# Two-layer transformer forward with windowed, gated linear and latent attention and MLP

A Trainium2 kernel in Tile, and a series of changes to it. Each change is traced through the code, then its result is given.

Each of the two layers normalises the activations, projects them, mostly into DRAM buffer `zs`, runs three kinds of attention, and closes with an output projection and a squared-ReLU MLP. Most matmul operands are split into high and low F32R parts by `copy` and `sub_l`, so that a product is summed from several matmuls in a PSUM bank. Python generators yield estimated costs, and `drive` uses them to interleave projection work (the filler) with attention work in code order. Tiles share slots by tag, and the framework derives semaphores and slot waits from the tiles' accesses. In the windowed branch `attention` runs score, transpose and value steps with a lag of three, and `ca_sample` handles the 128 sample positions from scores collected in `box["scs"]`.

## The inputs

The reference program's inputs, by name, type and shape:

~~~text
x_prompt: float32 [1, 1024, 1024]
x_sample: float32 [8, 16, 1024]
cache_mla_ckv: float32 [2, 8, 128, 128]
cache_mla_krope: float32 [2, 8, 128, 32]
state_gla: float32 [2, 8, 4, 64, 64]
cache_ca_k: float32 [2, 8, 128, 6, 64]
cache_ca_v: float32 [2, 8, 128, 6, 64]
norm1: float32 [2, 1024]
w_in: float32 [2, 1024, 2608]
mla_q_norm: float32 [2, 256]
mla_w_qup: float32 [2, 256, 576]
mla_kv_norm: float32 [2, 128]
mla_w_kvup: float32 [2, 128, 768]
gla_w_gate2: float32 [2, 16, 256]
gla_gate_bias: float32 [2, 256]
gla_out_norm: float32 [2, 256]
ca_rel_bias: float32 [2, 257, 6]
w_out: float32 [2, 1024, 1024]
norm2: float32 [2, 1024]
w_up: float32 [2, 1024, 4096]
w_down: float32 [2, 4096, 1024]
final_norm: float32 [1024]
~~~

## The kernel

This version passes the check below. Parts that the changes do not touch are left out, as marked.

~~~python
from contextlib import ExitStack
import numpy as np
import concourse.bass as bass
import concourse.tile as tile
from concourse import mybir
from concourse.masks import make_identity
F32 = mybir.dt.float32
F32R = mybir.dt.float32r
U32 = mybir.dt.uint32
AF = mybir.ActivationFunctionType
ALU = mybir.AluOpType
AX = mybir.AxisListType
P = 128
DEPTH = 2
NP_ = 1024
NS = 128
NT = NP_ + NS
G = 384
NG = NT // G
KD = 8
EPS = 1e-6
NEG = -1.0e30
N_STREAM = 8
LEVELS = (32, 16, 8, 4, 2, 1)
MLA_SCALE2 = 96.0
SM_N1, SM_N2, SM_QN, SM_KVN, SM_GN, SM_GB = 0, 8, 16, 18, 19, 21
SM_W = 23
C_QL, C_CKV, C_MIX, C_GQ, C_GK, C_GO, C_CQ, C_CK, C_CV, C_GV = 0, 2, 3, 4, 6, 8, 10, 13, 16, 19
N_CH = 21
def body(ctx, tc, t):
    nc = tc.nc
    cpool = ctx.enter_context(tc.tile_pool(name="const", bufs=1))
    hpool = ctx.enter_context(tc.tile_pool(name="h", bufs=48))
    ppool = ctx.enter_context(tc.tile_pool(name="piece", bufs=8))
    wpool = ctx.enter_context(tc.tile_pool(name="wts", bufs=3))
    small = ctx.enter_context(tc.tile_pool(name="small", bufs=4))
    V, S, T, GP = nc.vector, nc.scalar, nc.tensor, nc.gpsimd
    uid = [0]
    NOSYNC = mybir.DependencyInfo(mybir.DependencyClass.NoSync, mybir.DependencyReason.SCHED_ONLY)
    def nm(s):
        uid[0] += 1
        return f"{s}_{uid[0]}"
    def mm(*a, **k):
        i = T.matmul(*a, **k).ins
        if infill[0]:
            while len(fq) > thr[0]:
                fq.pop(0)
            if len(fq) >= thr[0]:
                tc.add_manual_dep(i, fq.pop(0), NOSYNC, reason="order")
            fq.append(i.name)
    infill, fq = [False], []
    SQ_POOL = ((5, 7), (2, 5, 7))
    thr = [20]
    TH = (20, 16, 20, 16)
    def tr(out, in_, idn):
        T.transpose(out, in_, idn)
    def load(dst, src):
        nc.sync.dma_start(dst, src)
    def store(dst, src):
        nc.sync.dma_start(dst, src)
    def open_pool(stack, s):
        return stack.enter_context(tc.tile_pool(name=nm(s), bufs=1, reuse_waits="tile"))
    def hpc(s, dt=F32R):
        return hpool.tile([P, G], dt, tag="h", name=nm(s))
    def hset(s):
        return [(hpc(s + "H"), hpc(s + "L")) for _ in range(NG)]
    def piece(s, shape=None, dt=F32):
        return ppool.tile(list(shape) if shape else [P, G], dt, tag="p", name=nm(s))
    pstack = ExitStack()
    pcur = {}
    def banks(**bufs):
        pstack.close()
        pcur.clear()
        pcur.update(pool=pstack.enter_context(tc.tile_pool(name=nm("psum"), bufs=1, space=bass.MemoryType.PSUM,
                                                           reuse_waits="tile")), **bufs)
    def bank(tag, s):
        return pcur["pool"].tile([P, 512], F32, tag=tag, name=nm(s), bufs=pcur[tag])
    banks(d=6, nm=2)
    def sm(s, w=1, bufs=12):
        return small.tile([P, w], F32, tag=f"sm{w}", name=nm(s), bufs=bufs)
    S.preload_act_table_set("natural_log_exp_and_others")
    ident = cpool.tile([P, P], F32, name="ident")
    make_identity(nc, ident)
    onec = cpool.tile([P, 1], F32, name="onec")
    V.memset(onec, 1.0)
    hsel = cpool.tile([P, 2], F32, name="hsel")
# ... lines 87 to 89 left out
    rope = cpool.tile([P, NT], F32, name="rope")
    lmask = cpool.tile([P, 6, 64], F32, name="lmask")
    smask = cpool.tile([P, N_STREAM], F32, name="smask")
    fnorm = cpool.tile([P, KD], F32, name="fnorm")
    rm = cpool.tile([P, G + P], F32, name="rm")
# ... lines 95 to 97 left out
    cqbd = cpool.tile([P, N_STREAM, 32], F32, name="cqbd")
    GP.memset(cqbd.rearrange("p s k -> p (s k)"), 0.0)
    def sub_l(eng, lo, src, h):
        eng.tensor_tensor(lo, src, h.bitcast(F32), ALU.subtract)
    wextra, wturn = [None], [0]
    def wsplit(src, shape, name, eng=None):
        raw = wpool.tile([P] + shape, F32, tag="wr", name=nm(name + "r"), bufs=2)
        nc.sync.dma_start(raw, src)
        wturn[0] += 1
        pool, n = (wextra[0], 1) if wextra[0] is not None and wturn[0] % 3 == 0 else (wpool, 2)
        h = pool.tile([P] + shape, F32R, tag="wh", name=nm(name + "h"), bufs=n)
        lo = pool.tile([P] + shape, F32R, tag="wl", name=nm(name + "l"), bufs=n)
        S.activation(h, raw, AF.Copy)
        sub_l(eng or V, lo, raw, h)
        return h, lo
    def copy(o, i, scale=1.0):
        S.activation(o, i, AF.Copy, scale=scale)
    def gsl(g):
        return slice(g * G, (g + 1) * G)
    def inv_rms(srcs, width, scale=1.0, heads=1, pool=SQ_POOL):
        pt = bank("nm" if "nm" in pcur else "tp", "ms")
        accs = {}
        for i, c in enumerate(srcs):
            q = ppool.tile([P, G], F32, tag="q", name=nm("sq"), bufs=4)
# ... lines 122 to 150 left out
    def norm_group(xs, gains, hs, g, pool=SQ_POOL):
        r = inv_rms([x[:, gsl(g)] for x in xs], 1024.0, pool=pool)
        for c in range(KD):
            hs[c].append((hpc("hH"), hpc("hL")))
            f = piece("hf")
            V.scalar_tensor_tensor(f, xs[c][:, gsl(g)], gains[:, c:c + 1], r, ALU.mult, ALU.mult)
            copy(hs[c][g][0], f)
            sub_l(V if c % 2 else GP, hs[c][g][1], f, hs[c][g][0])
    def new_h():
        return [[] for _ in range(KD)]
    def dense3():
        return [bank("d", "z")[:, :G] for _ in range(3)]
    def mm_step(outs, w, r, first, last_):
        for i, (wi, ri) in enumerate(((0, 0), (0, 1), (1, 0))):
            for g, o in outs:
                mm(o, w[wi], r[g][ri], start=first and i == 0, stop=last_ and i == 2)
    STEP = 3 * 3 * 163
    xstack = ExitStack()
    xpool = open_pool(xstack, "x")
    xs = [xpool.tile([P, NT], F32, name=nm("x")) for _ in range(KD)]
    smls = [cpool.tile([P, SM_W], F32, name=f"smalls{l}") for l in range(DEPTH)]
    first = (C_CQ, C_CK, C_CV)
    def load_first(l, i):
        return wsplit(t["w_in"][l, first[i]], [KD, P], f"win{first[i]}", GP if i == l == 0 else V)
# ... lines 175 to 190 left out
    for l in range(DEPTH):
# ... lines 192 to 196 left out
        emitted = set()
        def z_evac(ci, g, o):
            gs = gsl(g)
            z = piece("z")
# ... lines 201 to 230 left out
            if lo < gs.stop:
                if C_CK <= ci < C_CV:
                    store(t["o_ck"][l, ci - C_CK, :, lo - 512:gs.stop - 512], z[:, lo - gs.start:])
                if C_CV <= ci < C_GV:
                    store(t["o_cv"][l, ci - C_CV, :, lo - 512:gs.stop - 512], z[:, lo - gs.start:])
        def behind_norm(ws, put):
            for g in range(NG):
                for i, w in enumerate(ws):
                    o = bank("d", "z")[:, :G]
                    for k in range(KD):
                        mm_step([(g, o)], (w[0][:, k, :], w[1][:, k, :]), hs[k], k == 0, k == KD - 1)
                    put(i, g, o)
        qlat, qls = [], ([], [])
        order = (C_CQ + 1, C_CK + 1, C_CV + 1, C_CQ + 2, C_CK + 2, C_CV + 2, C_MIX, C_GQ, C_GK, C_GV, C_GO,
                 C_GQ + 1, C_GK + 1, C_GV + 1, C_GO + 1, C_CKV)
        def dense(o, w, r, n):
            for k in range(n):
                mm_step([(0, o)], (w[0][:, k, :], w[1][:, k, :]), [r(k)], k == 0, k == n - 1)
        weng = [GP]
        def in_filler():
            for ci in order:
                w = wsplit(t["w_in"][l, ci], [KD, P], f"win{ci}", weng[0])
                for g in range(NG):
                    o = bank("d", "z")[:, :G]
                    dense(o, w, lambda k: hs[k][g], KD)
                    z_evac(ci, g, o)
                    if g == NG - 1:
                        emitted.add(ci)
                    yield KD * STEP / 3
            ws = [wsplit(t["w_in"][l, C_QL + c], [KD, P], "winq", weng[0]) for c in range(2)]
            for g in range(NG):
                for c in range(2):
# ... lines 263 to 265 left out
                    yield KD * STEP / 3
                if g == 1 and 0 in done:
                    os1[0] = load_o(KOUT, 0)
            emitted.update((C_QL, C_QL + 1))
        hs = new_h()
        for g in range(NG):
            with tc.high_priority(offset=100):
                norm_group(xs, sml[:, SM_N1:SM_N1 + 8], hs, g, ((), ()) if l == g == 0 else SQ_POOL)
        if l > 0:
            for c in range(KD):
# ... lines 276 to 280 left out
        def first_put(i, g, o):
            z_evac(first[i], g, o)
# ... lines 283 to 288 left out
        def ensure(*cis):
            while any(c not in emitted for c in cis):
                next(filler[0])
        def drive(primary, pc, fc):
            pd = fd = 0.0
            while True:
                if filler[0] is not None and fd / fc < pd / pc:
                    try:
                        infill[0] = True
                        c = next(filler[0])
                        infill[0] = False
                        if c is not None:
                            fd += c
                            continue
                    except StopIteration:
                        infill[0] = False
                        filler[0] = None
                try:
# ... lines 307 to 310 left out
        def drain():
            if filler[0] is not None:
                for _ in filler[0]:
                    pass
            filler[0] = None
        def merge(*gens):
            gens = list(gens)
            while gens:
                for x in list(gens):
                    try:
                        yield next(x)
                    except StopIteration:
                        gens.remove(x)
        def attention(unit_iter, ap, wmax, ny, lag):
            state = {}
            def s_step(u, a):
                W = u.nk(a) * P
                halves = [(0, W)] if W <= 512 else [(0, W // 2), (W // 2, W)]
                sc = [bank("s", "s") for _ in halves]
                u.scores(a, sc, halves, W)
# ... lines 331 to 333 left out
                for x, (lo, hi) in enumerate(halves):
                    V.tensor_reduce(ng[:, x:x + 1], sc[x][:, :hi - lo], AX.X, ALU.max, negate=True)
                if n > 1:
                    V.tensor_tensor(ng[:, 0:1], ng[:, 0:1], ng[:, 1:2], ALU.min)
                pr = ap.tile([P, wmax], F32, tag="P", name=nm("P"), bufs=lag + 1)
                for x, (lo, hi) in enumerate(halves):
                    S.activation(pr[:, lo:hi], sc[x][:, :hi - lo], AF.Exp, bias=ng[:, 0:1], accum_out=ss[:, x:x + 1])
                if n > 1:
                    V.tensor_tensor(ss[:, 0:1], ss[:, 0:1], ss[:, 1:2], ALU.add)
                V.reciprocal(ss[:, 0:1], ss[:, 0:1])
                V.tensor_scalar(pr[:, :W], pr[:, :W], ss[:, 0:1], None, ALU.mult)
                return pr
            def t_step(u, a, pr):
                if a == 0:
# ... lines 348 to 350 left out
                    for x in range(0, n, 4):
                        u.pt.append([ap.tile([P, ny if x else 4, 256], F32R, tag=f"PT{x // 4}{y}", name=nm("PT"), bufs=1 if x else 2)
                                     for y in range(2)])
                    for aa in range(2):
                        for j in range(n):
                            if not (u.j0(aa) <= lo + j < u.j0(aa) + u.nk(aa)):
                                for q in u.pt[j // 4]:
                                    GP.memset(q[:, j % 4, aa * P:(aa + 1) * P].bitcast(F32), 0.0)
                base = u.j0(a) - u.jlo
                j = 0
                while j < u.nk(a):
                    x = (base + j) // 4
                    n = min(u.nk(a) - j, 4 * (x + 1) - (base + j))
# ... lines 364 to 366 left out
                    s0 = (base + j) % 4
                    hh, ll = (q[:, s0:s0 + n, a * P:(a + 1) * P] for q in u.pt[x])
                    tv = tp[:, :n * P].rearrange("p (j k) -> p j k", k=P)
                    copy(hh, tv)
                    sub_l(V, ll, tv, hh)
                    j += n
                    yield n * 109
            def pv_step(u):
                po = bank("pv", "pv")
                for w in range(2):
                    for j in range(u.nj):
                        mm(po[:, :256], u.v(u.jlo + j), u.pt[j // 4][w][:, j % 4, :],
                           start=(w == 0 and j == 0), stop=(w == 1 and j == u.nj - 1))
                hr, br = (slice(0, 64), slice(64, 128)) if u.h == 0 else (slice(64, 128), slice(0, 64))
                tm = piece("ob", [P, 256])
                copy(tm[hr], po[br, :256])
                if isinstance(u.npass, float):
                    tn = piece("ob", [P, 256])
                    copy(tn[hr], po[hr, :256])
                    GP.tensor_tensor(tm[hr], tn[hr], tm[hr], ALU.add)
                else:
                    V.tensor_tensor(tm[hr], po[hr, :256], tm[hr], ALU.add)
                store(osd[u.ochunk, hr, 256 * u.I:256 * u.I + 256], tm[hr])
                done.add(("pv", u.ochunk, u.h, u.I))
            todo = []
            pend = None
            for u in unit_iter:
                for a in range(2):
                    todo.append((u, a, s_step(u, a)))
                    yield u.nk(a) * P * u.npass / 2.4
                    if pend is not None:
                        pv_step(pend)
                        yield pend.nj * 218
                        pend = None
                    if len(todo) > lag:
                        yield from t_step(*todo[0])
                        if todo[0][1] == 1:
                            pend = todo[0][0]
                        todo.pop(0)
            while todo:
                if pend is not None:
                    pv_step(pend)
                    yield pend.nj * 218
                    pend = None
                yield from t_step(*todo[0])
                if todo[0][1] == 1:
                    pend = todo[0][0]
                todo.pop(0)
            pv_step(pend)
            yield pend.nj * 218
        def v_split(dst, src):
            sv = src.rearrange("p n (h d) -> p n h d", d=64)
            copy(dst[:, :, 0::3, :], sv)
            sub_l(V, dst[:, :, 1:3, :], sv, dst[:, :, 0::3, :])
        class CaUnit:
            npass = 2
            def __init__(u, pr, h, I):
                u.p, u.h, u.I, u.ochunk = pr, h, I, 5 + pr.p
            def j0(u, a):
                return max(0, 2 * u.I + a - 4)
            def nk(u, a):
                return 2 * u.I + a + 1 - u.j0(a)
            def scores(u, a, sc, halves, W):
                i = 2 * u.I + a
                qH, qL, kS = u.p.heads[u.h]
                qs, c0 = slice(i * P, (i + 1) * P), u.j0(a) * P
                for x, (lo, hi) in enumerate(halves):
                    hi = max(hi, 256)
                    ks = slice(c0 + lo, c0 + hi)
                    o = sc[x][:, :hi - lo]
                    mm(o, qH[:, qs], kS[:, ks], start=True, stop=False)
                    mm(o, qL[:, qs], kS[:, ks], start=False, stop=True)
            def mask(u, a, sc, W):
                i = 2 * u.I + a
                n = min(256, W)
                near = sc[0][:, W - n:W] if W <= 512 else sc[1][:, W // 2 - n:W // 2]
                V.tensor_tensor(near, near, u.p.nb[:, u.h, 256 - n:256], ALU.add)
                if i >= 4:
                    V.memset(sc[0][64:128, 0:64], NEG)
            def v(u, j):
                return u.p.v[j // 4][:, j % 4, 2 * u.h:2 * u.h + 2, :].rearrange("p a d -> p (a d)")
        b0 = cpool.tile([P, 6], F32, name=f"b0_{l}", tag="b0")
        sbias = cpool.tile([96, 144], F32, name=f"sbias_{l}", tag="sbias")
        class CaPair:
            pass
        def ca_setup(p, ap):
            ensure(C_CQ + p, C_CK + p, C_CV + p)
            c = CaPair()
            c.p, c.heads = p, {}
            c.nb = ap.tile([P, 2, 256], F32, tag="nb", name=nm("nb"), bufs=2)
            load(c.nb, t["nbias"][l][:, 2 * p:2 * p + 2, :])
            if p == 0:
                load(b0, t["bias0"][l])
                load(sbias, t["sbias"][l])
            V.tensor_tensor(c.nb, c.nb, b0[:, 2 * p:2 * p + 2, None].to_broadcast([P, 2, 256]), ALU.subtract)
            V.memset(c.nb[0:64, :, 192:256], NEG)
            c.kc = ap.tile([P, N_STREAM, 144], F32, tag="kc", name=nm("kc"))
            load(c.kc[:, :, 0:128], t["ca_kT"][l, p])
            return c
        def ca_head(c, h, ap):
            qH, qL, kS = (ap.tile([P, NP_], F32R, tag="hl", name=nm(n), bufs=6) for n in ("qH", "qL", "kS"))
            hr = slice(64 * h, 64 * h + 64)
            for g in range(NG):
                lo, hi = g * G, min(NP_, (g + 1) * G)
                w = hi - lo
                for ci in (C_CQ, C_CK):
                    f = piece("cf")
                    for y in range(2):
                        load(f[64 * y:64 * y + 64], zs[ci + c.p, hr, gsl(g)])
                    if ci == C_CQ:
                        copy(qH[:, lo:hi], f[:, 0:w])
                        sub_l(GP, qL[:, lo:hi], f[:, 0:w], qH[:, lo:hi])
                        if g == 2:
                            GP.tensor_copy(cqbd[hr, :, 16 * h:16 * h + 16],
                                           f[hr, 256:384].rearrange("p (s i) -> p s i", i=16))
                    else:
                        copy(kS[:, lo:hi], f[:, 0:w])
                        sub_l(GP, kS[64:128, lo:hi], f[64:128, 0:w], kS[64:128, lo:hi])
                        if g == 2:
                            GP.tensor_copy(c.kc[hr, :, 128:144], f[hr, 256:384].rearrange("p (s i) -> p s i", i=16))
            c.heads[h] = qH, qL, kS
        def ca_setup2(c, ap, box):
            p = c.p
            c.v = [ap.tile([P, 4, 4, 64], F32R, tag="v", name=nm("cvhl"), bufs=3) for _ in range(2)]
            for g in range(NG):
                f = piece("cvf")
                load(f, zs[C_CV + p, :, gsl(g)])
                tp = bank("tp", "cvt")
                for j in range(3):
                    tr(tp[:, j * P:(j + 1) * P], f[:, j * P:(j + 1) * P], ident)
                tv = tp[:, :G].rearrange("p (n k) -> p n k", k=P)
                for lo, hi, dst in (((0, 3, (0, 0)),), ((0, 1, (0, 3)), (1, 3, (1, 0))), ((0, 2, (1, 2)),))[g]:
                    x, y = dst
                    v_split(c.v[x][:, y:y + hi - lo], tv[:, lo:hi])
                if g == 2:
                    copy(box["vs"][:, p, :], tp[:, 256:384])
                yield 330
        def ca_scores(c, box):
            p = c.p
            r3 = slice(32 * p, 32 * p + 32)
            for s0 in range(0, N_STREAM, 3):
                n = min(3, N_STREAM - s0)
                pt = bank("pv", "cass")
                for j in range(n):
                    mm(pt[r3, j * 144:(j + 1) * 144], cqbd[:, s0 + j, :], c.kc[:, s0 + j, :], start=True, stop=True)
                copy(box["scs"][r3, s0:s0 + n, :], pt[r3, :n * 144].rearrange("p (s k) -> p s k", k=144))
        def ca_stream(box):
            with ExitStack() as stack:
                ap = open_pool(stack, "ca")
                def sample():
                    while 2 not in scored:
                        yield 0
                    yield from ca_sample(ap, box)
                c = ca_setup(0, ap)
                ca_head(c, 0, ap)
                yield 10
                yield from ca_setup2(c, ap, box)
                scored = set()
                for p in range(3):
                    nxt = []
                    def units():
                        for h in range(2):
                            for I in range(4):
                                if I == 2 and h == 0:
                                    ca_head(c, 1, ap)
                                if I == 1 and h == 1:
                                    ca_scores(c, box)
                                    scored.add(c.p)
                                if I == 2 and h == 1 and p < 2:
                                    nxt.append(ca_setup(p + 1, ap))
                                    ca_head(nxt[0], 0, ap)
                                yield CaUnit(c, h, I)
                    if p < 2:
                        yield from attention(units(), ap, 5 * P, 2, 3)
                    else:
                        yield from merge(attention(units(), ap, 5 * P, 2, 3), sample())
                    if p < 2:
                        c = nxt[0]
                        yield from ca_setup2(c, ap, box)
        def sample_softmax(sc):
            mx = sm("smx", N_STREAM, 4)
            V.tensor_reduce(mx[:96], sc, AX.X, ALU.max)
            V.tensor_tensor(sc, sc, mx[:96, :, None].to_broadcast([96, N_STREAM, 144]), ALU.subtract)
            S.activation(sc, sc, AF.Exp)
            V.tensor_reduce(mx[:96], sc, AX.X, ALU.add)
            V.reciprocal(mx[:96], mx[:96])
            V.tensor_tensor(sc, sc, mx[:96, :, None].to_broadcast([96, N_STREAM, 144]), ALU.mult)
        def sample_pt(pnew, pc, pn, sc):
            GP.memset(pnew, 0.0)
            for s in range(N_STREAM):
                GP.tensor_copy(pnew[:, s, 16 * s:16 * s + 16], sc[:, s, 128:144])
            yield 1000
            for dst, src in ((pc, sc), (pn, pnew)):
                for a in (0, 4):
                    pt = bank("tp", "spt")
                    for j in range(4):
                        tr(pt[:, j * 96:(j + 1) * 96], src[:, a + j, 0:128], ident[:96, :96])
                    copy(dst[:, a:a + 4, :], pt[:, :384].rearrange("p (j k) -> p j k", k=96))
                    yield 400
        def ca_sample(ap, cbox):
            scs = cbox["scs"]
            V.tensor_tensor(scs, scs, sbias[:, None, :].to_broadcast([96, N_STREAM, 144]), ALU.add)
            sample_softmax(scs)
            yield 1500
            pnew = ap.tile([96, N_STREAM, P], F32, tag="hl", name=nm("pnew"), bufs=6)
            pc = ap.tile([P, N_STREAM, 96], F32, tag="kc", name=nm("ptc"))
            pn = ap.tile([P, N_STREAM, 96], F32, tag="v", name=nm("ptn"), bufs=3)
            yield from sample_pt(pnew, pc, pn, scs)
            for hp in range(3):
                vc = ap.tile([P, N_STREAM, P], F32, tag="hl", name=nm("vc"), bufs=6)
                load(vc, t["ca_v"][l, hp])
                yield 500
                po = bank("pv", "caso")
                for h in range(2):
                    hr = slice(64 * h, 64 * h + 64)
                    hd = 2 * hp + h
                    for s in range(N_STREAM):
                        mm(po[hr, 16 * s:16 * s + 16], vc[:, s, hr], pc[:, s, hd * 16:hd * 16 + 16],
                           start=(s == 0), stop=False)
                    mm(po[hr, :P], cbox["vs"][:, hp, hr], pn[:, :, hd * 16:hd * 16 + 16], start=False, stop=True)
                    yield 1100
                o = piece("ocs", [P, P])
                copy(o, po[:, :P])
                store(osd[5 + hp, :, NP_:NT], o)
        class GlaUnit:
            pass
        def gla_prep(p, g, gp):
            ensure(C_MIX, C_GQ + p, C_GK + p, C_GV + p, C_GO + p)
            u = GlaUnit()
            u.p, u.g = p, g
            gs = gsl(g)
            mix = piece("mix", [48, G])[32:48]
            load(mix, zs[C_MIX, 0:16, gs])
            gx = gp.tile([P, 3, G], F32, tag="gx", name=nm("gx"), bufs=3)
            u.gq, u.gk, u.b = gx[:, 0], gx[:, 1], gx[:, 2]
            load(u.gq, zs[C_GQ + p, :, gs])
            load(u.gk, zs[C_GK + p, :, gs])
            pt = bank("tp", "gate")
            mm(pt[:, :G], gate2[:, p * P:(p + 1) * P], mix, start=True, stop=True)
            bias = sml[:, SM_GB + p:SM_GB + p + 1]
            az = piece("az")
            la = piece("la")
            S.activation(az, pt[:, :G], AF.Abs, bias=bias)
            V.tensor_scalar(la, pt[:, :G], bias, 0.0, ALU.add, ALU.min)
            S.activation(az, az, AF.Exp, scale=-1.0)
            S.activation(az, az, AF.Ln, bias=onec)
            V.tensor_tensor(la, la, az, ALU.subtract)
            V.tensor_tensor_scan(u.b, rm[:, P:P + G] if g == 2 else rm[:, 0:G], la, 0.0, ALU.mult, ALU.add)
            yield 640
            qk = piece("qk")
            GP.tensor_tensor(qk, u.gq, u.gk, ALU.mult)
            u.ga = gp.tile([P, 9, P], F32, tag="ga", name=nm("ga"), bufs=3)
            pd = bank("tp", "diag")
            for j in range(3):
                mm(pd[:, 2 * j:2 * j + 2], qk[:, j * P:(j + 1) * P], hsel, start=True, stop=True)
            d6 = sm("d6", 6)
            copy(d6, pd[:, 0:6])
            for j in range(6):
                S.activation(u.ga[:, j, :], ident, AF.Copy, scale=d6[:, j:j + 1])
            units.append(u)
            yield 640
        units, turn = [], [0]
        def gla_levels(u, gp, mq):
            g = u.g
            for li, s in enumerate(LEVELS):
                nt = 2 if g == 2 and s >= 16 else 3
                w = nt * P
                M = gp.tile([P, G], F32, tag="M", name=nm("M"), bufs=3)
# ... lines 635 to 644 left out
                for h in range(2):
                    hr = slice(64 * h, 64 * h + 64)
                    (GP if h else V).tensor_tensor(q2[hr, h, :w // 2].rearrange("p (n s) -> p n s", s=s),
                                                   mv[hr, :, 1, :], qv[hr, :, 1, :], ALU.mult)
                lv = bank("lv", "lev")
                for j in range(nt):
                    mm(lv[:, j * P:(j + 1) * P], M[:, j * P:(j + 1) * P], q2[:, :, j * 64:(j + 1) * 64],
                       start=True, stop=True)
                o = u.ga[:, 0:2 * nt, :].rearrange("p j (n t s) -> p j n t s", t=2, s=s)[:, :, :, 1, :]
                src = lv[:, :nt * P].rearrange("p (j n s) -> p j n s", j=2 * nt, s=s)
# ... lines 655 to 657 left out
        def gla_out(u, gp, kz, st, sbox):
            p, g = u.p, u.g
            gs = gsl(g)
            ntp = 2 if g == 2 else 3
            vT = piece("gvT")
            load(vT, zs[C_GV + p, :, gs])
            gd = gp.tile([P, 3, G], F32, tag="gd", name=nm("gd"), bufs=2)
            ge = gp.tile([P, 2, G], F32, tag="ge", name=nm("ge"), bufs=2)
            D, kp, qe = gd[:, 0], gd[:, 1], gd[:, 2]
            og, e = ge[:, 0], ge[:, 1]
            for lo, hi, w in ((0, ntp * P, 64),) + (((256, 384, 16),) if g == 2 else ()):
                n = (hi - lo) // w
                bv = u.b[:, lo:hi].rearrange("p (n s) -> p n s", s=w)
# ... lines 671 to 685 left out
            for c in range(2):
                rows = slice(64 * c, 64 * c + 64)
                copy(kz[rows, :ntp, c, :], tp[rows, :ntp * P].rearrange("p (j n) -> p j n", n=P))
            if g == 2:
# ... lines 690 to 694 left out
            for c in range(2 * ntp):
                mm(up_(c), kz[:, c // 2, c % 2, :], gv[:, c // 2, :], start=True, stop=True)
            yield 2 * ntp * 213
            po = bank("pv", "glao")
            for j in range(3):
                for h in range(2):
                    mm(po[64 * h:64 * h + 64, j * P:(j + 1) * P], gv[:, j, 64 * h:64 * h + 64], u.ga[:, 2 * j + h, :],
                       start=(j == 0), stop=False)
            yield 6 * 213
            slot = lambda c: (6 * g + c) % 7
            for c in range(2 * ntp):
                for h in range(2):
                    hr = slice(64 * h, 64 * h + 64)
                    V.scalar_tensor_tensor(st[hr, slot(c + 1), hr], st[hr, slot(c), hr],
                                           D[hr, c * 64 + 63:c * 64 + 64], up_(c)[hr, hr], ALU.mult, ALU.add)
                yield 150
            for c in range(2 * ntp):
                mm(po[:, c * 64:c * 64 + 64], st[:, slot(c), :], qe[:, c * 64:c * 64 + 64], start=False,
                   stop=(g < 2 and c == 5))
            yield 2 * ntp * 213
            if g == 2:
                for h in range(2):
                    hr = slice(64 * h, 64 * h + 64)
                    store(t["o_pst"][l, p, hr, :], st[hr, slot(4), hr])
                s0 = sbox[0]
                for s in range(N_STREAM):
                    mm(po[:, 256 + 16 * s:272 + 16 * s], s0[:, s, :], qe[:, 256 + 16 * s:272 + 16 * s],
                       start=False, stop=(s == N_STREAM - 1))
                vx = gp.tile([P, 2, N_STREAM, 64], F32, tag="vx", name=nm("vx"))
                s1 = gp.tile([P, N_STREAM, 64], F32, tag="s1", name=nm("s1"), bufs=1)
                pu = bank("tp", "Us")
                for h in range(2):
                    hr = slice(64 * h, 64 * h + 64)
                    GP.tensor_tensor(vx[:, h], smask[:, :, None].to_broadcast([P, N_STREAM, 64]),
                                     gv[:, 2, None, hr].to_broadcast([P, N_STREAM, 64]), ALU.mult)
                    mm(pu[hr, :], kst[:, hr], vx[:, h].rearrange("p s v -> p (s v)"), start=True, stop=True)
                    dl = D[hr, 256:384].rearrange("p (s i) -> p s i", i=16)[:, :, 15:16]
                    GP.tensor_tensor(s1[hr], s0[hr, :, hr], dl.to_broadcast([64, N_STREAM, 64]), ALU.mult)
                    V.tensor_tensor(s1[hr], pu[hr, :].rearrange("p (s v) -> p s v", v=64), s1[hr], ALU.add)
# ... lines 734 to 749 left out
        def gla_stream():
            with ExitStack() as stack:
                yield from gla_units(open_pool(stack, "gla"))
        def gla_units(gp):
            todo = [(p, g) for g in range(NG) for p in range(2)]
            mq = [gp.tile([P, 2, 192], F32, name=nm("mq")) for _ in range(3)]
            kz = [gp.tile([P, 3, 2, P], F32, name=nm("kz")) for _ in range(2)]
# ... lines 757 to 760 left out
            sbd = [gp.tile([P, 7, P], F32, name=nm("sbd")) for _ in range(2)]
# ... lines 762 to 765 left out
            for n, (p, g) in enumerate(todo):
                sbox = []
                if g == 2:
                    s0 = gp.tile([P, N_STREAM, P], F32, tag="s0", name=nm("s0"), bufs=2)
# ... lines 770 to 779 left out
            def __init__(u, pr, h, I):
                u.p, u.h, u.I, u.ochunk = pr, h, I, pr.p
            def j0(u, a):
                return 0
            def nk(u, a):
                return 2 * u.I + a + 1
            def scores(u, a, sc, halves, W):
                i = 2 * u.I + a
                qH, qL = (x[0:96, (i % 3) * P:(i % 3 + 1) * P] for x in u.p.q[u.h][i // 3])
                kH, kL = u.p.k[u.h]
                for x, (lo, hi) in enumerate(halves):
                    hi = max(hi, 256)
                    o = sc[x][:, :hi - lo]
                    mm(o, qH, kH[0:96, lo:hi], start=True, stop=False)
                    mm(o, qH, kL[0:96, lo:hi], start=False, stop=False)
                    mm(o, qL, kH[0:96, lo:hi], start=False, stop=True)
            def mask(u, a, sc, W):
                if W <= 512:
                    V.memset(sc[0][0:64, W - 64:W], NEG)
                else:
                    V.memset(sc[1][0:64, W // 2 - 64:W // 2], NEG)
            def v(u, j):
                return u.p.v[j // 4][:, j % 4, 2 * u.h:2 * u.h + 2, :].rearrange("p a d -> p (a d)")
# ... lines 803 to 820 left out
        def mla_keys(mp):
            ks = [[mp.tile([P, NP_], F32R, name=nm("k")) for _ in range(2)] for _ in range(2)]
            for g in range(NG):
                lo, hi = g * G, min(NP_, (g + 1) * G)
                kr = piece("krf")
                load(kr[64:96], zs[C_MIX, 64:96, gsl(g)])
                for kH, kL in ks:
                    copy(kH[64:96, lo:hi], kr[64:96, 0:hi - lo])
                    sub_l(V, kL[64:96, lo:hi], kr[64:96, 0:hi - lo], kH[64:96, lo:hi])
            mla["ks"] = ks
# ... lines 831 to 878 left out
        def mla_values(c, mp, x):
            c.v.append(mp.tile([P, 4, 4, 64], F32R, tag="v", name=nm("mvhl"), bufs=3))
            if True:
                o = bank("d", "mv")
                for j in range(4):
                    tt = 4 * x + j
                    mm(o[:, j * P:(j + 1) * P], mla["ckv"][tt // 3][:, tt % 3 * P:(tt % 3 + 1) * P],
                       mla["wv"][:, c.p * P:(c.p + 1) * P], start=True, stop=True)
                v_split(c.v[x], o.rearrange("p (n k) -> p n k", k=P))
                yield 4 * 213
        def run(gen):
            for _ in gen:
                pass
        def mla_stream(mp):
# ... lines 893 to 898 left out
            extra = []
            def units():
                for p in range(3):
                    c = pairs[p]
                    for h in range(2):
                        for I in range(4):
                            u = MlaUnit(c, h, I)
                            if I == 1 and h == 0:
                                run(mla_values(c, mp, 1))
                            if I == 1 and (p, h) != (2, 1):
                                nh = 2 * p + h + 1
                                if nh % 2 == 0:
                                    extra.append(mla_values(pairs[nh // 2], mp, 0))
                                extra.append(mla_head(pairs[nh // 2], nh))
                            if I == 0:
                                while extra:
                                    run(extra.pop(0))
                            yield u
# ... lines 917 to 925 left out
        def mla_sample(sp):
            kcm = sp.tile([P, N_STREAM, 144], F32, name=nm("kcm"))
            krc = sp.tile([P, N_STREAM, 144], F32, name=nm("krc"))
# ... lines 929 to 933 left out
            kct = sp.tile([P, N_STREAM, P], F32, name=nm("kct"))
            load(kct, t["mla_ckv"][l])
            yield 500
            scs = sp.tile([96, N_STREAM, 144], F32, name=nm("scm"))
# ... lines 938 to 953 left out
            pnew = sp.tile([96, N_STREAM, P], F32, name=nm("pnew"))
            pc = sp.tile([P, N_STREAM, 96], F32, name=nm("ptc"))
            pn = sp.tile([P, N_STREAM, 96], F32, name=nm("ptn"))
            yield from sample_pt(pnew, pc, pn, scs)
            ut = sp.tile([P, 6, P], F32, name=nm("ut"))
# ... lines 959 to 976 left out
        KMLA = range(3)
        def load_o(ks, g):
            hl = []
            for k in ks:
                f = piece("of")
                load(f, osd[k, :, gsl(g)])
                o = hpc("oH"), hpc("oL")
                copy(o[0], f)
                sub_l(V if k % 2 else GP, o[1], f, o[0])
                hl.append(o)
            return hl
        KOUT = range(3, KD)
        os1 = {}
        def out_proj(ks, gs, src, put):
            n = len(ks)
            for m in range(KD):
                w = wsplit(t["w_out"][l, m][:, ks[0]:ks[0] + n, :], [n, P], "wo1", GP)
                for g in gs:
                    xo = piece("xo")
                    load(xo, src[:, m, gsl(g)])
                    o = bank("d", "z")[:, :G]
                    dense(o, w, lambda k: os1[g][k], n)
                    put(m, g, o, xo)
                    yield STEP / 3 * n
        done = set()
        def put_part(m, g, o, xo):
            V.tensor_tensor(xo, o, xo, ALU.add)
            store(t["xpart"][:, m, gsl(g)], xo)
        def all_filler():
# ... lines 1006 to 1017 left out
            for k in KMLA:
                raw = wpool.tile([P, KD, P], F32, tag="wr", name=nm("wor"), bufs=2)
# ... lines 1020 to 1036 left out
        def ca_stage():
            with ExitStack() as outer:
                op = open_pool(outer, "cao")
                box = dict(scs=op.tile([96, N_STREAM, 144], F32, name=nm("scs")),
                           vs=op.tile([P, 3, P], F32, name=nm("cvs")))
                yield from ca_stream(box)
# ... lines 1043 to 1057 left out
        xs = [xpool.tile([P, NT], F32, name=nm("x")) for _ in range(KD)]
        banks(d=4, tp=2, pv=2)
        def out_last(gs):
            for m in range(KD):
                for g in gs:
                    xo = piece("xo")
                    load(xo, t["xpart"][:, m, gsl(g)])
                    o = bank("d", "z")[:, :G]
                    for i in range(len(KMLA)):
                        mm_step([(0, o)], [wo[i][y][m // 3][:, m % 3, :] for y in range(2)], [os2[g][i]],
                                i == 0, i == len(KMLA) - 1)
                    V.tensor_tensor(xs[m][:, gsl(g)], o, xo, ALU.add)
                    yield STEP
# ... lines 1071 to 1087 left out
        def u_evac(u, g, o):
            uh, ul = u[g]
            r = piece("relu")
            S.activation(r, o, AF.Relu)
            S.activation(uh, r, AF.Square)
            GP.tensor_tensor(r, r, r, ALU.mult)
            sub_l(V, ul, r, uh)
        def new_u():
            return [tuple(upool.tile([P, G], F32R, tag="u", name=nm("u"), bufs=24) for _ in range(2)) for _ in range(NG)]
        def up(f):
            w = wsplit(t["w_up"][l, f], [KD, P], "wup")
            u = new_u()
            outs = list(enumerate(dense3()))
            for k in range(KD):
                mm_step(outs, (w[0][:, k, :], w[1][:, k, :]), hs[k], k == 0, k == KD - 1)
            for g, o in outs:
                u_evac(u, g, o)
            return u
        def down(fb, us):
            for half in range(2):
                w = wsplit(t["w_down"][l, fb, half], [2, 512], "wdn")
                for m in range(4):
                    outs = list(enumerate(dense3()))
                    for k in range(2):
                        mm_step(outs, (w[0][:, k, m * P:(m + 1) * P], w[1][:, k, m * P:(m + 1) * P]), us[k],
                                k == 0, k == 1)
                    x = xs[half * 4 + m]
                    for g, o in outs:
                        V.tensor_tensor(x[:, gsl(g)], o, x[:, gsl(g)], ALU.add)
        def down_last(fb, us):
            ws = [wsplit(t["w_down"][l, fb, half], [2, 512], "wdn") for half in range(2)]
            for g in range(NG):
                for m in range(8):
                    o = bank("d", "z")[:, :G]
                    w = ws[m // 4]
                    c = slice((m % 4) * P, (m % 4 + 1) * P)
                    for k in range(2):
                        mm_step([(g, o)], (w[0][:, k, c], w[1][:, k, c]), us[k], k == 0, k == 1)
                    V.tensor_tensor(xs[m][:, gsl(g)], o, xs[m][:, gsl(g)], ALU.add)
# ... lines 1127 to 1157 left out
def host_inputs(i):
    a = {k: np.asarray(v) for k, v in i.items()}
    L = DEPTH
# ... lines 1161 to 1202 left out
    pos = np.concatenate([np.arange(1024), np.tile(128 + np.arange(16), 8)]).astype(np.float32)
# ... lines 1204 to 1214 left out
OUTS = {
# ... lines 1216 to 1218 left out
def build(arrays):
# ... lines 1220 to 1222 left out
    for k, v in arrays.items():
        feeds[f"in_{k}_dram"] = v
        t[k] = nc.dram_tensor(f"in_{k}_dram", v.shape, F32, kind="ExternalInput").ap()
    for i, (k, shape) in enumerate(OUTS.items()):
        t[k] = nc.dram_tensor(f"out_{i}_dram", shape, F32, kind="ExternalOutput").ap()
    for k, shape in (("xspill", (P, KD, NT)), ("xpart", (P, KD, NT)), ("zs", (DEPTH, N_CH, P, NT)),
                     ("os", (DEPTH, KD, P, NT))):
        t[k] = nc.dram_tensor(f"{k}_dram", shape, F32, kind="Internal").ap()
# ... lines 1231 to 1248 left out
def kernel(**inputs):
    from concourse.bass_utils import run_bass_kernel_spmd as _run
    nc, feeds = build(host_inputs(inputs))
    r = _run(nc, [feeds], core_ids=[0])
    return host_outputs([r.results[0][f"out_{i}_dram"] for i in range(len(OUTS))])
~~~

## The check

Each version is built for the chip and then run in the instruction-level simulator with its race detector on. The run must end, and the outputs must be finite and agree with the reference within bounds. A version can fail by a data race (a PSUM bank conflict among them), a semaphore race, a deadlock, NaN or inf, wrong values, a read of memory that it has not written, or a refusal by the build. The simulator fills memory that was never written with NaN and refuses most reads of bytes that still belong to an earlier tile. Tile gives a tile its slot at its first write; tiles of one tag take their slots in the order in which the code first writes them, while other ready work may be reordered; a deadlock over slots is found when the kernel is built.

## Change 1, to the kernel above

~~~diff
--- before.py
+++ after.py
@@ -510,6 +510,7 @@
                 for j in range(n):
                     mm(pt[r3, j * 144:(j + 1) * 144], cqbd[:, s0 + j, :], c.kc[:, s0 + j, :], start=True, stop=True)
                 copy(box["scs"][r3, s0:s0 + n, :], pt[r3, :n * 144].rearrange("p (s k) -> p s k", k=144))
+                yield n * 245
         def ca_stream(box):
             with ExitStack() as stack:
                 ap = open_pool(stack, "ca")
~~~

This change adds `yield n * 245` to the loop of `ca_scores`, after the copy into `box["scs"]`, and leaves its call in `units()` as it is. Two things are to be checked: whether each bank `pt` tagged `"pv"` is copied out before its slot is reused, and whether the call in `units()` executes the body of `ca_scores`, so that `box["scs"]` is written before `ca_sample` reads it.

In `ca_scores` each pass takes `pt = bank("pv", "cass")`, writes at most three blocks of 144 columns, 432 of the bank's 512, and copies `pt[r3, :n * 144]` into `box["scs"]`. The new line stands after that copy, and a slot is released only when all accessors of its tile are done. Wherever this body runs, each bank is emptied before its slot passes on.

A Python function that contains `yield` is a generator function: calling it runs none of its body. `units()` has the bare statement `ca_scores(c, box)`, with no `yield from` and no loop that consumes it, so each of the three calls makes a generator and drops it. The copies for s0 = 0, 3 and 6 of all three pairs are never issued. The next line, `scored.add(c.p)`, still runs, so `sample()` leaves its wait once 2 is in `scored` and enters `ca_sample`. Its first instruction, `V.tensor_tensor(scs, scs, sbias...`, reads 96 rows of `scs` that no instruction has written. A chip would compute the sample attention from whatever those bytes held before.

Verdict: it reads memory that it has not written, or goes out of bounds.

Result: the version read memory that it had not written, or went out of bounds.

~~~text
RuntimeError: Attempt to read data for sbuf tensor scs_152_695 (id: 150) accessed memory that's potentially conflicting with
  - x_3_98 (line 170, 
~~~

## Change 2, to the kernel above

~~~diff
--- before.py
+++ after.py
@@ -419,7 +419,7 @@
             copy(dst[:, :, 0::3, :], sv)
             sub_l(V, dst[:, :, 1:3, :], sv, dst[:, :, 0::3, :])
         class CaUnit:
-            npass = 2
+            npass = 3
             def __init__(u, pr, h, I):
                 u.p, u.h, u.I, u.ochunk = pr, h, I, 5 + pr.p
             def j0(u, a):
@@ -428,14 +428,15 @@
                 return 2 * u.I + a + 1 - u.j0(a)
             def scores(u, a, sc, halves, W):
                 i = 2 * u.I + a
-                qH, qL, kS = u.p.heads[u.h]
+                hr = slice(64 * u.h, 64 * u.h + 64)
                 qs, c0 = slice(i * P, (i + 1) * P), u.j0(a) * P
                 for x, (lo, hi) in enumerate(halves):
                     hi = max(hi, 256)
                     ks = slice(c0 + lo, c0 + hi)
                     o = sc[x][:, :hi - lo]
-                    mm(o, qH[:, qs], kS[:, ks], start=True, stop=False)
-                    mm(o, qL[:, qs], kS[:, ks], start=False, stop=True)
+                    mm(o, u.p.qH[hr, qs], u.p.kH[hr, ks], start=True, stop=False)
+                    mm(o, u.p.qH[hr, qs], u.p.kL[hr, ks], start=False, stop=False)
+                    mm(o, u.p.qL[hr, qs], u.p.kH[hr, ks], start=False, stop=True)
             def mask(u, a, sc, W):
                 i = 2 * u.I + a
                 n = min(256, W)
@@ -460,31 +461,25 @@
                 load(sbias, t["sbias"][l])
             V.tensor_tensor(c.nb, c.nb, b0[:, 2 * p:2 * p + 2, None].to_broadcast([P, 2, 256]), ALU.subtract)
             V.memset(c.nb[0:64, :, 192:256], NEG)
+            c.qH, c.qL, c.kH, c.kL = (ap.tile([P, NP_], F32R, tag="hl", name=nm(n), bufs=6)
+                                      for n in ("qH", "qL", "kH", "kL"))
             c.kc = ap.tile([P, N_STREAM, 144], F32, tag="kc", name=nm("kc"))
             load(c.kc[:, :, 0:128], t["ca_kT"][l, p])
-            return c
-        def ca_head(c, h, ap):
-            qH, qL, kS = (ap.tile([P, NP_], F32R, tag="hl", name=nm(n), bufs=6) for n in ("qH", "qL", "kS"))
-            hr = slice(64 * h, 64 * h + 64)
             for g in range(NG):
                 lo, hi = g * G, min(NP_, (g + 1) * G)
-                w = hi - lo
-                for ci in (C_CQ, C_CK):
+                for ci, hh, ll in ((C_CQ, c.qH, c.qL), (C_CK, c.kH, c.kL)):
                     f = piece("cf")
-                    for y in range(2):
-                        load(f[64 * y:64 * y + 64], zs[ci + c.p, hr, gsl(g)])
-                    if ci == C_CQ:
-                        copy(qH[:, lo:hi], f[:, 0:w])
-                        sub_l(GP, qL[:, lo:hi], f[:, 0:w], qH[:, lo:hi])
-                        if g == 2:
+                    load(f, zs[ci + p, :, gsl(g)])
+                    copy(hh[:, lo:hi], f[:, 0:hi - lo])
+                    sub_l(GP, ll[:, lo:hi], f[:, 0:hi - lo], hh[:, lo:hi])
+                    if g == 2 and ci == C_CK:
+                        GP.tensor_copy(c.kc[:, :, 128:144], f[:, 256:384].rearrange("p (s i) -> p s i", i=16))
+                    elif g == 2:
+                        for h in range(2):
+                            hr = slice(64 * h, 64 * h + 64)
                             GP.tensor_copy(cqbd[hr, :, 16 * h:16 * h + 16],
                                            f[hr, 256:384].rearrange("p (s i) -> p s i", i=16))
-                    else:
-                        copy(kS[:, lo:hi], f[:, 0:w])
-                        sub_l(GP, kS[64:128, lo:hi], f[64:128, 0:w], kS[64:128, lo:hi])
-                        if g == 2:
-                            GP.tensor_copy(c.kc[hr, :, 128:144], f[hr, 256:384].rearrange("p (s i) -> p s i", i=16))
-            c.heads[h] = qH, qL, kS
+            return c
         def ca_setup2(c, ap, box):
             p = c.p
             c.v = [ap.tile([P, 4, 4, 64], F32R, tag="v", name=nm("cvhl"), bufs=3) for _ in range(2)]
@@ -501,8 +496,6 @@
                 if g == 2:
                     copy(box["vs"][:, p, :], tp[:, 256:384])
                 yield 330
-        def ca_scores(c, box):
-            p = c.p
             r3 = slice(32 * p, 32 * p + 32)
             for s0 in range(0, N_STREAM, 3):
                 n = min(3, N_STREAM - s0)
@@ -510,36 +503,25 @@
                 for j in range(n):
                     mm(pt[r3, j * 144:(j + 1) * 144], cqbd[:, s0 + j, :], c.kc[:, s0 + j, :], start=True, stop=True)
                 copy(box["scs"][r3, s0:s0 + n, :], pt[r3, :n * 144].rearrange("p (s k) -> p s k", k=144))
+                yield n * 245
         def ca_stream(box):
             with ExitStack() as stack:
                 ap = open_pool(stack, "ca")
-                def sample():
-                    while 2 not in scored:
-                        yield 0
-                    yield from ca_sample(ap, box)
                 c = ca_setup(0, ap)
-                ca_head(c, 0, ap)
                 yield 10
                 yield from ca_setup2(c, ap, box)
-                scored = set()
                 for p in range(3):
                     nxt = []
                     def units():
-                        for h in range(2):
-                            for I in range(4):
-                                if I == 2 and h == 0:
-                                    ca_head(c, 1, ap)
-                                if I == 1 and h == 1:
-                                    ca_scores(c, box)
-                                    scored.add(c.p)
-                                if I == 2 and h == 1 and p < 2:
+                        for I in range(4):
+                            for h in range(2):
+                                if I == 3 and h == 1 and p < 2:
                                     nxt.append(ca_setup(p + 1, ap))
-                                    ca_head(nxt[0], 0, ap)
                                 yield CaUnit(c, h, I)
                     if p < 2:
                         yield from attention(units(), ap, 5 * P, 2, 3)
                     else:
-                        yield from merge(attention(units(), ap, 5 * P, 2, 3), sample())
+                        yield from merge(attention(units(), ap, 5 * P, 2, 3), ca_sample(ap, box))
                     if p < 2:
                         c = nxt[0]
                         yield from ca_setup2(c, ap, box)
~~~

This change has `ca_setup` build one `qH`, `qL`, `kH`, `kL` set per pair, scores each head in three 64-row matmuls, and moves the sample scores into `ca_setup2`. Two things are to be checked: whether the next pair's four `"hl"` tiles obtain slots under `bufs=6` while the current pair's last units remain, and whether all rows of `box["scs"]` are written before `ca_sample` reads them.

`ca_setup` takes four of the six "hl" slots, and `units()` calls `ca_setup(p + 1, ap)` at I = 3, h = 1, just before it yields the pair's last unit. The next `qH` and `qL` take the two free slots. `kH` and `kL` wait for tiles of the current pair, whose last readers are that unit's `scores`. Those matmuls read only the current pair's tiles and write "s" banks, and nothing in the unit needs the next `kH`, so the wait ends. The `f` pieces held meanwhile are three of eight "p" slots. The single "kc" slot is free by then, since its readers now stand in `ca_setup2`, ahead of the units. In the last pair `pnew` and `vc` use the two spare "hl" slots in turn, `pn` takes the third "v" slot, and `pc` gets the "kc" slot, because the last readers of `c.kc` stand in `ca_setup2`, ahead of `ca_sample` in tag order for the "pv" banks too.

`r3 = slice(32 * p, 32 * p + 32)` covers rows 0 to 95 over three pairs, and s0 = 0, 3, 6 covers 3 + 3 + 2 = 8 streams. `yield from ca_setup2(c, ap, box)` exhausts the generator, once before the loop and once after each of the first two pairs. All 96 rows are therefore written ahead of the `merge` that starts `ca_sample`.

Verdict: it passes the check.

Result: the version passed the check.

## Change 3, to the kernel above

~~~diff
--- before.py
+++ after.py
@@ -539,7 +539,7 @@
                     if p < 2:
                         yield from attention(units(), ap, 5 * P, 2, 3)
                     else:
-                        yield from merge(attention(units(), ap, 5 * P, 2, 3), sample())
+                        yield from merge(attention(units(), ap, 5 * P, 2, 3), ca_sample(ap, box))
                     if p < 2:
                         c = nxt[0]
                         yield from ca_setup2(c, ap, box)
~~~

This change merges `ca_sample(ap, box)` directly with the last pair's `attention`, in place of `sample()`, which first yields until 2 is in `scored`. Two things are to be checked: whether the tiles that `ca_sample` takes under `"hl"`, `"kc"` and `"v"` obtain slots beside the last pair's tiles, and whether `ca_scores` has written rows 64 to 95 of `box["scs"]` before `ca_sample` reads them.

The last pair's two `c.v` tiles leave the third "v" slot for `pn`. In "hl", head 0 holds three of six slots, and `pnew` takes a fourth. Tag "kc" has one slot, since neither `c.kc` nor `pc` gives `bufs` and the pool has `bufs=1`. `c.kc` keeps it until its last readers, the matmuls of `ca_scores`, are done.

`merge` advances each generator once per round. In rounds 3 and 4 `ca_sample` fills two "tp" banks whose `copy(dst[:, a:a + 4, :]...` makes the first writes to `pc`; those banks stay occupied. In round 8 it writes `po = bank("pv", "caso")` with matmuls that read `pc`. `ca_scores` runs only before the sixth unit, after ten score steps, so its "pv" bank `pt` comes later in tag order. `pc` waits for `c.kc`, `c.kc` for the `pt` matmuls, `pt` for `po`, and `po` for `pc`: the circle closes.

Rows 64 to 95 of `scs` are also read, in round 1, before `ca_scores` writes them. The slot circle is met first because the build finds it before any simulation.

Verdict: it deadlocks.

Result: the version deadlocked.

~~~text
DeadlockException: Deadlock detected!
Tile PT_679_3342 (needed by I-3348, InstMemset from kernel.py::358) is waiting for a slot of tag 'PT00' of pool 'ca_154' (bufs=2); all of that tag's slots are held by PT_612_2955, PT_648_3145.
Tile PT_704_3481 (needed by I-3483, InstMemset from kernel.py::358) is waiting for a slot of tag 'PT10' of pool 'ca_154' (bufs=1); all of that tag's slots are held by PT_681_3344.
Tile PT_680_3343 (needed by I-3349, InstMemset from kernel.py::358) is waiting for a slot of tag 'PT01' of pool 'ca_154' (bufs=2); all of that tag's slots are held by PT_613_2956, PT_649_3146.
Tile PT_705_3482 (needed by I-3484, InstMemset from kernel.py::358) is waiting for a slot of tag 'PT11' of pool 'ca_154' (bufs=1); all of that tag's slots are held by PT_682_3345.
[cut]
~~~
